# A change to a kernel

A Trainium2 kernel in Tile. Each change is traced through the code before it is run; then its result is given, and at the end why.

## The inputs

From the reference program:

~~~python
D_MODEL = 2048
BATCH = 1
SEQ = 512
DEPTH = 2
N_MIXERS = 2
N_FOX = (DEPTH + 1) // 2
N_RWKV = DEPTH // 2
FOX_HEAD_DIM = 64
FOX_HEADS = D_MODEL // FOX_HEAD_DIM
Q_BLOCK = 128
RWKV_HEAD_DIM = 64
RWKV_HEADS = D_MODEL // RWKV_HEAD_DIM
DECAY_LORA = max(32, int(round(1.8 * math.sqrt(D_MODEL) / 32)) * 32)
ICLR_LORA = max(32, int(round(1.8 * math.sqrt(D_MODEL) / 32)) * 32)
VRES_LORA = max(32, int(round(1.3 * math.sqrt(D_MODEL) / 32)) * 32)
N_SHIFT_MIX = 6
NORM_EPS = 1e-6
LNX_EPS = 64e-5
kernel_name = "fox_rwkv7_interleaved_adaln_trunk"
_drawn_inputs = setup_inputs
def setup_inputs(seed: int = 0) -> dict:
    key = jax.random.key(seed)
    ks = iter(jax.random.split(key, 40))
    D, H = D_MODEL, FOX_HEADS
    def nrm(shape, scale):
        return jax.random.normal(next(ks), shape, jnp.float32) * scale
    def uni(shape, lo, hi):
        return jax.random.uniform(next(ks), shape, jnp.float32, minval=lo, maxval=hi)
    return {
        "x": nrm((BATCH, SEQ, D), 1.0),
        "c": nrm((BATCH, D), 1.0),
        "norm_w": 1.0 + nrm((DEPTH, D), 0.02),
        "w_mod": nrm((DEPTH, D, 3 * D), D ** -0.5),
        "b_mod": nrm((DEPTH, 3 * D), 0.02),
        "fox_w_in": nrm((N_FOX, D, 4 * D + H), D ** -0.5),
        "fox_b_f": uni((N_FOX, H), 1.0, 4.0),
        "fox_q_norm_w": 1.0 + nrm((N_FOX, FOX_HEAD_DIM), 0.02),
        "fox_k_norm_w": 1.0 + nrm((N_FOX, FOX_HEAD_DIM), 0.02),
        "fox_w_out": nrm((N_FOX, D, D), D ** -0.5),
        "rwkv_mu": uni((N_RWKV, N_SHIFT_MIX, D), 0.0, 1.0),
        "rwkv_w_in": nrm((N_RWKV, 4, D, D), D ** -0.5),
        "rwkv_w0": uni((N_RWKV, D), -6.0, -1.0),
        "rwkv_w1": nrm((N_RWKV, D, DECAY_LORA), D ** -0.5),
        "rwkv_w2": nrm((N_RWKV, DECAY_LORA, D), 0.5 * DECAY_LORA ** -0.5),
        "rwkv_a0": nrm((N_RWKV, D), 0.1),
        "rwkv_a1": nrm((N_RWKV, D, ICLR_LORA), D ** -0.5),
        "rwkv_a2": nrm((N_RWKV, ICLR_LORA, D), 0.5 * ICLR_LORA ** -0.5),
        "rwkv_v0": nrm((N_RWKV, D), 0.1),
        "rwkv_v1": nrm((N_RWKV, D, VRES_LORA), D ** -0.5),
        "rwkv_v2": nrm((N_RWKV, VRES_LORA, D), 0.5 * VRES_LORA ** -0.5),
        "rwkv_k_k": 0.85 + nrm((N_RWKV, D), 0.02),
        "rwkv_k_a": 1.0 + nrm((N_RWKV, D), 0.02),
        "rwkv_r_k": nrm((N_RWKV, RWKV_HEADS, RWKV_HEAD_DIM), 0.1),
        "rwkv_lnx_w": 1.0 + nrm((N_RWKV, D), 0.02),
        "rwkv_lnx_b": nrm((N_RWKV, D), 0.02),
        "rwkv_w_out": nrm((N_RWKV, D, D), D ** -0.5),
    }
def setup_inputs(seed=0):
    import zlib
    import numpy as np
    out = dict(_drawn_inputs(seed))
    spreads = {}
    factors = {'norm_w': 3.114,
     'fox_q_norm_w': 8.0,
     'fox_k_norm_w': 8.0,
     'rwkv_a0': 3.169,
     'rwkv_v0': 2.924,
     'rwkv_lnx_w': 40.631,
     'rwkv_lnx_b': 39.123,
     'rwkv_k_k': 4.902,
     'rwkv_k_a': 2.676}
    for name, (base, spread) in spreads.items():
        noise = np.random.default_rng([zlib.crc32(name.encode()), seed]).standard_normal(out[name].shape)
        drawn = base * np.exp(spread * noise) if base else spread * noise
        out[name] = __import__('jax').numpy.asarray(drawn.astype(out[name].dtype))
    for name, factor in factors.items():
        out[name] = (out[name] * factor).astype(out[name].dtype)
    return out
~~~

## The kernel

This version passes the check below. Parts that the changes do not touch are left out, as marked.

~~~python
from contextlib import ExitStack, contextmanager
from heapq import heappop, heappush
import numpy as np
import concourse.bass as bass
import concourse.tile as tile
from concourse import mybir
from concourse.masks import make_identity
F = mybir.dt.float32
R = mybir.dt.float32r
AF = mybir.ActivationFunctionType
OP = mybir.AluOpType
AX = mybir.AxisListType
PSUM = bass.MemoryType.PSUM
DRAM = bass.MemoryType.DRAM
P = 128
T = 512
D = 2048
KT = D // P
H = 32
DH = 64
C = 64
NCH = T // C
LW, LA_, LV = 96, 96, 64
NS0 = 32 + 6 * P
NS1 = 6 * P
NL = LW + LA_ + LV
EDEC = float(np.exp(-0.5))
LN2 = float(np.log(2.0))
V_NW, V_BM, V_MU = 0, 2, 8
V_W0, V_A0, V_V0, V_KK, V_KA, V_RK, V_LW, V_LB = 14, 15, 16, 17, 18, 19, 20, 21
NV = 22
def wtiles(w):
    n = w.shape[1] // P
    return np.ascontiguousarray(w.reshape(KT, P, n, P).transpose(2, 1, 0, 3))
def lay(x, c, norm_w, w_mod, b_mod, fox_w_in, fox_b_f, fox_q_norm_w, fox_k_norm_w,
# ... lines 36 to 60 left out
    o["qkw"] = ac(np.stack([np.tile(fox_q_norm_w[0], 2), np.tile(fox_k_norm_w[0], 2)], 1))
    o["bf"] = ac(fox_b_f.T)
    return {k: ac(v, dtype=np.float32) for k, v in o.items()}
class InOrder:
    def __init__(self, tc, engine):
        self.tc, self.engine, self.on, self.last = tc, engine, False, None
    def __getattr__(self, name):
        f = getattr(self.engine, name)
        def issue(*a, **k):
            with ExitStack() as s:
                if self.on and self.last is not None:
                    s.enter_context(self.tc.issue_after(self.last.ins))
                self.last = f(*a, **k)
            return self.last
        return issue
    @contextmanager
    def behind(self):
        on, self.on = self.on, True
        yield
        self.on = on
class Flow:
    def __init__(self):
        self.u, self.n, self.heap = 0, 0, []
    def start(self, at, task):
        self.n += 1
        heappush(self.heap, (at, self.n, task))
    def tick(self):
        while self.heap and self.heap[0][0] <= self.u:
            at, _, task = heappop(self.heap)
            d = next(task, None)
            if d is not None:
                self.start(at + d, task)
        self.u += 1
    def drain(self):
        while self.heap:
            self.tick()
def body(ctx, tc, a, out, dbg=None, stop=0):
    nc = tc.nc
    pe, act, dve, pool, sp = (InOrder(tc, e) for e in (nc.tensor, nc.scalar, nc.vector,
                                                       nc.gpsimd, nc.sync))
    dbg = dbg or {}
    cp = ctx.enter_context(tc.tile_pool(name="cp", bufs=1))
    wp = ctx.enter_context(tc.tile_pool(name="wp", bufs=3))
# ... lines 104 to 106 left out
    def act_pool(name, bufs):
        ast.close()
        cur["a"] = ast.enter_context(tc.tile_pool(name=name, bufs=bufs, side="right",
                                                   reuse_waits="tile"))
    pst = ExitStack()
    ctx.callback(pst.close)
    def psum(name, **tags):
        pst.close()
        cur["p"] = pst.enter_context(tc.tile_pool(name=name, bufs=1, space=PSUM,
                                                  reuse_waits="tile"))
        cur["t"] = tags
        assert sum(tags.values()) <= 8
    dr = ctx.enter_context(tc.tile_pool(name="dr", bufs=1, space=DRAM))
    def bank(tag, bufs=None):
        return cur["p"].tile([P, T], F, tag=tag, bufs=cur["t"][tag], name=tag)
    vecs = cp.tile([P, NV, KT], F, name="vecs")
    sp.dma_start(vecs, a["vecs"])
    qkw = cp.tile([P, 2], F, name="qkw")
    sp.dma_start(qkw, a["qkw"])
    bf = cp.tile([32, 1], F, name="bf")
    sp.dma_start(bf, a["bf"])
    ident = cp.tile([P, P], F, name="ident")
    make_identity(nc, ident)
    blk = cp.tile([P, P], F, name="blk")
# ... lines 131 to 133 left out
    onesD = cp.tile([P, P], F, name="onesD")
    pool.memset(onesD, 1.0 / D)
    eps = cp.tile([P, 1], F, name="eps")
    pool.memset(eps, 1e-6)
    one = cp.tile([P, 1], F, name="one")
    pool.memset(one, 1.0)
    qwn = cp.tile([P, 1], F, name="qwn")
    pool.tensor_scalar(qwn, qkw[:, 0:1], DH ** -0.5, None, op0=OP.mult)
    bsc = cp.tile([P, 2, KT], F, name="bsc")
    for l in range(2):
        pool.tensor_scalar(bsc[:, l, :], vecs[:, V_BM + 3 * l + 1, :], 1.0, None, op0=OP.add)
    omu = cp.tile([P, 6, KT], F, name="omu")
    pool.tensor_scalar(omu, vecs[:, V_MU:V_MU + 6, :], -1.0, 1.0, op0=OP.mult, op1=OP.add)
    mraw = cp.tile([P, 6, KT], F, name="mraw")
    shift = cp.tile([P, 2, KT], F, name="shift")
    scale = cp.tile([P, 2, KT], F, name="scale")
    gate = cp.tile([P, 2, KT], F, name="gate")
    lneps = cp.tile([P, 1], F, name="lneps")
    pool.memset(lneps, 64e-5)
    lnb = cp.tile([P, 1], F, name="lnb")
    pool.memset(lnb, 10.0 * LN2)
    rmask = cp.tile([P, NCH, C], F, name="rmask")
    pool.memset(rmask, 1.0)
    pool.memset(rmask[:, :, 0:1], 0.0)
    center = cp.tile([P, P], F, name="center")
    pool.tensor_tensor(out=center, in0=ident, in1=blk, op=OP.subtract)
    mk = cp.tile([P, 2, C], F, name="mk")
# ... lines 161 to 166 left out
    vfT = dr.tile([KT, P, T], F, name="vfT")
    x1d = dr.tile([KT, P, T], F, name="x1d")
    qrow = dr.tile([2, H, T], F, name="qrow")
    krow = dr.tile([2, H, T], F, name="krow")
    h1d = dr.tile([KT, P, T + 1], F, name="h1d")
    eId = dr.tile([KT, P, NCH * (C + 1)], F, name="eId")
    atd = dr.tile([KT, P, NCH, C], F, name="atd")
    bkd = dr.tile([KT, P, 2, NCH, C], F, name="bkd")
    qtd = dr.tile([KT, P, NCH, C], F, name="qtd")
    mld = dr.tile([4, P, 32, 32], F, name="mld")
    qld = dr.tile([4, P, 32, 32], F, name="qld")
    kTd = dr.tile([KT, P, T], F, name="kTd")
    ipd = dr.tile([KT, P, T], F, name="ipd")
    aad = dr.tile([KT, P, T], F, name="aad")
    svd = dr.tile([KT, P, T], F, name="svd")
    rTd = dr.tile([KT, P, T], F, name="rTd")
    vvd = dr.tile([KT, P, T], F, name="vvd")
    vtd = dr.tile([KT, T, P], F, name="vtd")
    ypd = dr.tile([KT, P, T], F, name="ypd")
    gd = dr.tile([KT, P, T], F, name="gd")
    def act_hi(hi, src):
        act.activation(hi, src, AF.Copy)
    def split(hi, lo, src):
        act_hi(hi, src)
        dve.tensor_tensor(out=lo, in0=src, in1=hi, op=OP.subtract)
    def new_act(k):
        hi = cur["a"].tile([P, T], R, tag="hi", name="hi")
        lo = cur["a"].tile([P, T], R, tag="lo", name="lo")
        return hi, lo
    def wload(src, nk, m, tag="", pool_=None, bufs=None):
        q = pool_ or wp
        raw = q.tile([P, nk, m], F, tag="raw" + tag, name="raw", bufs=bufs or (2 if q is wp else None))
        sp.dma_start(raw, src)
        hi = q.tile([P, nk, m], R, tag="whi" + tag, name="whi", bufs=bufs)
        lo = q.tile([P, nk, m], R, tag="wlo" + tag, name="wlo", bufs=bufs)
        split(hi, lo, raw)
        return hi, lo
    def mm3(o, w, k, x, first, last, m0=0, m1=P):
        wh, wl = w
        xh, xl = x
        pe.matmul(o, wh[:, k, m0:m1], xh, start=first, stop=False)
        pe.matmul(o, wl[:, k, m0:m1], xh, start=False, stop=False)
        pe.matmul(o, wh[:, k, m0:m1], xl, start=False, stop=last)
    def proj(src, A):
        o = bank("pj")
        for h in range(2):
            w = wload(src[:, 8 * h:8 * h + 8, :], 8, P)
            for k in range(8):
                mm3(o, w, k, A[8 * h + k], h == 0 and k == 0, h == 1 and k == 7)
        return o
    def mod_unit(mp, cb, l, part, t):
        w = mp.tile([P, D], F, tag="wm", name="wm")
# ... lines 219 to 232 left out
    def silu_c(mp):
        cb = mp.tile([P, D], F, name="cb", bufs=1)
        sp.dma_start(cb, a["c"].broadcast_to([P, D]))
        i = act.activation(cb, cb, AF.Silu)
        return cb, i
    def table(name, after):
        with tc.issue_after(after.ins):
            i = act.preload_act_table_set(name)
        return tc.issue_after(i.ins)
    def mix(q, hp, n, k, to):
        m = q.tile([P, T], F, tag="m", name="m")
        act.activation(m, hp[:, 1:], AF.Copy, scale=omu[:, n, k:k + 1])
        dve.scalar_tensor_tensor(out=m, in0=hp[:, 0:T], scalar=vecs[:, V_MU + n, k:k + 1],
                                 in1=m, op0=OP.mult, op1=OP.add)
        split(to[0], to[1], m)
    def rstd_of(q, src, e, ev, tag, refine=True, bufs=None):
        r = q.tile([P, T], F, tag=tag, name=tag, bufs=bufs)
        act.activation(r, src, AF.Ln, bias=e)
        act.activation(r, r, AF.Exp, scale=-0.5)
        if refine:
            u = q.tile([P, T], F, tag=tag + "u", name=tag + "u")
            dve.scalar_tensor_tensor(out=u, in0=src, scalar=ev, in1=r, op0=OP.add, op1=OP.mult)
            dve.scalar_tensor_tensor(out=u, in0=u, scalar=-0.5, in1=r, op0=OP.mult, op1=OP.mult)
            dve.scalar_tensor_tensor(out=r, in0=u, scalar=1.5, in1=r, op0=OP.add, op1=OP.mult)
        return r
    A = []
    act_pool("ap0", 16)
    psum("ps0", pj=3, ss=1, S=2, tr=1, pv=1)
    with ExitStack() as s0:
        rp = s0.enter_context(tc.tile_pool(name="rp0", bufs=1, reuse_waits="tile"))
        with tc.tile_pool(name="st0", bufs=2, reuse_waits="tile") as q, tc.tile_pool(name="mod0", bufs=2, reuse_waits="tile") as mp:
# ... lines 264 to 267 left out
            for k in range(KT):
                x = rp.tile([P, T], F, tag=f"r{k}", name=f"x{k}")
                sp.dma_start(x, a["xT"][k])
                xs.append(x)
                sq = q.tile([P, T], F, tag="sq", name="sq")
# ... lines 273 to 278 left out
            for k in range(KT):
# ... lines 280 to 282 left out
                xn = q.tile([P, T], F, tag="xn", name="xn")
# ... lines 284 to 290 left out
        og = [rp.tile([P, T], F, tag=f"r{k}", name=f"og{k}") for k in range(KT)]
        def gates(fp, q):
            u = q.tile([32, T], F, tag="u", name="u", bufs=1)
            act.activation(u, fp[0:32], AF.Identity, bias=bf)
            e = q.tile([32, T], F, tag="e", name="e", bufs=1)
# ... lines 296 to 298 left out
            lf = q.tile([32, T], F, tag="lf", name="lf", bufs=1)
            dve.scalar_tensor_tensor(out=lf, in0=u, scalar=0.0, in1=e, op0=OP.min,
                                     op1=OP.subtract)
            on = q.tile([32, T], F, tag="on", name="on", bufs=1)
            pool.memset(on, 1.0)
            cum = q.tile([32, T], F, tag="cum", name="cum", bufs=1)
            dve.tensor_tensor_scan(out=cum, data0=on, data1=lf, initial=0.0, op0=OP.mult,
                                   op1=OP.add)
            ncum = q.tile([32, T], F, tag="ncum", name="ncum", bufs=1)
# ... lines 308 to 312 left out
        with tc.tile_pool(name="fg", bufs=1, reuse_waits="tile") as q:
            gates(st[0], q)
        with tc.tile_pool(name="at", bufs=2, reuse_waits="tile") as q:
            cmask = q.tile([P, T], F, name="cmask", bufs=1)
# ... lines 317 to 319 left out
            def qknorm(o, wcol, rows, j, tag):
                sq = q.tile([P, T], F, tag="sq", name="sq")
# ... lines 322 to 325 left out
                t = q.tile([66, 2, T], F, tag=tag, name=tag)
# ... lines 327 to 332 left out
            def values(o, j):
                vT = q.tile([P, T], F, tag="vT", name="vT")
                act.activation(vT, o, AF.Copy)
                sp.dma_start(vfT[j], vT)
                tr = bank("tr")
                for i in range(4):
                    pe.transpose(tr[:, i * P:(i + 1) * P], vT[:, i * P:(i + 1) * P], ident)
                v = q.tile([P, 4, P], F, tag="vt", name="vt")
                dve.tensor_copy(v, tr.rearrange("p (i c) -> p i c", i=4))
                return v
            def attend(j, qa, ka, v):
                pT = []
                for h in range(2):
                    pr = q.tile([P, 10 * P], F, tag="pr", name="pr")
                    off = [0, 1, 3, 6]
                    for i in range(4):
                        n = P * (i + 1)
                        S = bank("S")
                        pe.matmul(S[:, :n], qa[:, h, i * P:(i + 1) * P], ka[:, h, :n],
                                  start=True, stop=True)
                        Sm = q.tile([P, T], F, tag="Sm", name="Sm")
                        mx = q.tile([P, 3], F, tag="mx", name="mx", bufs=4)
# ... lines 355 to 362 left out
                        rc = q.tile([P, 1], F, tag="rc", name="rc", bufs=4)
# ... lines 364 to 366 left out
                    for b in range(4):
# ... lines 368 to 372 left out
                        t = q.tile([P, m], F, tag=f"pT{h}{b}", name="pT", bufs=1)
# ... lines 374 to 397 left out
        with tc.tile_pool(name="oz", bufs=2, reuse_waits="tile") as q, tc.tile_pool(name="mod1", bufs=2, reuse_waits="tile") as mp:
            cb, _ = silu_c(mp)
            for j in range(KT):
# ... lines 401 to 403 left out
                z = q.tile([P, T], F, tag="z", name="z")
                act.activation(z, o, AF.Silu)
                dve.tensor_tensor(out=og[j], in0=og[j], in1=z, op=OP.mult)
            G = []
# ... lines 408 to 410 left out
            acc = q.tile([P, T], F, name="acc", bufs=1)
            for j in range(KT):
                mod_unit(mp, cb, 1, 0, j)
                mod_unit(mp, cb, 1, 2, j)
                xr = q.tile([P, T], F, tag="xr", name="xr")
                sp.dma_start(xr, a["xT"][j])
                o = proj(a["wo0"][j], G)
                x = rp.tile([P, T], F, tag=f"r{j}", name=f"x1{j}")
# ... lines 419 to 426 left out
                else:
                    sq = q.tile([P, T], F, tag="sq", name="sq")
# ... lines 429 to 437 left out
        A = []
        ks = [bank(t) for t in ("pj", "pj", "x", "x", "S", "S")]
        with tc.tile_pool(name="st1", bufs=2, reuse_waits="tile") as q:
            for k in range(KT):
                xn = q.tile([P, T], F, tag="xn", name="xn")
                dve.tensor_tensor(out=xn, in0=x1[k], in1=rstd1, op=OP.mult)
                hp = q.tile([P, T + 1], F, tag="hp", name="hp")
# ... lines 445 to 453 left out
    def col(v, j):
        return vecs[:, v, j:j + 1]
    def load(q, src, tag, shape=(P, T), bufs=None):
        t = q.tile(list(shape), F, tag=tag, name=tag, bufs=bufs)
        sp.dma_start(t, src)
        return t
    def c3(t):
        return t.rearrange("p (c t) -> p c t", c=NCH)
    fl = Flow()
    NK = KT - len(ks)
    UV = NK * KT
    UR = UV + KT * KT
    UZ = UR + KT * KT
    UO = UZ + KT * KT
    UE = UO + KT * KT
    mq = ctx.enter_context(tc.tile_pool(name="mq", bufs=2, reuse_waits="tile"))
    pools = ExitStack()
    ctx.callback(pools.close)
    q = pools.enter_context(tc.tile_pool(name="kq", bufs=2, reuse_waits="tile"))
    tables = ExitStack()
    ctx.callback(tables.close)
    def mixed(n, to, k):
        hp = load(mq, h1d[k], "hp", (P, T + 1), bufs=5)
        yield 3
        to.append(new_act(k))
        m = mq.tile([P, T], F, tag="m", name="m", bufs=3)
        act.activation(m, hp[:, 1:], AF.Copy, scale=omu[:, n, k:k + 1])
        yield 0.6
        dve.scalar_tensor_tensor(out=m, in0=hp[:, 0:T], scalar=vecs[:, V_MU + n, k:k + 1],
                                 in1=m, op0=OP.mult, op1=OP.add)
        yield 0.6
        act_hi(to[k][0], m)
        yield 0.6
        dve.tensor_tensor(out=to[k][1], in0=m, in1=to[k][0], op=OP.subtract)
    def keep(j, o):
        t = mq.tile([P, T], F, tag="z", name="kt")
        act.activation(t, o, AF.Copy)
        yield 1.5
        sp.dma_start(kTd[j], t)
    lspan = ((0, LW), (LW, LW + LA_), (LW + LA_, NL))
    lb, la = [], []
    def lora_k(q, k):
        if k == 0:
            lb.extend(bank(t) for t in "SSy")
        hp = load(mq, h1d[k], "hp", (P, T + 1), bufs=5)
        raw = load(q, a["lora"][k], "rawl", (P, NL))
        yield 4
        wh = q.tile([P, 1, NL], R, tag="whl", name="whl")
        wl = q.tile([P, 1, NL], R, tag="wll", name="wll")
        act_hi(wh[:, 0], raw)
        ns = (1, 4, 3)
        ms = [q.tile([P, T], F, tag=f"m{n}", name="m", bufs=1) for n in ns]
        ts = [tuple(q.tile([P, T], R, tag=f"m{x}{n}", name="m" + x) for x in "hl") for n in ns]
        for i in range(6):
            if i == 1:
                dve.tensor_tensor(out=wl[:, 0], in0=raw, in1=wh[:, 0], op=OP.subtract)
            if i < 3:
                act.activation(ms[i], hp[:, 1:], AF.Copy, scale=omu[:, ns[i], k:k + 1])
            if 1 <= i < 4:
                dve.scalar_tensor_tensor(out=ms[i - 1], in0=hp[:, 0:T],
                                         scalar=vecs[:, V_MU + ns[i - 1], k:k + 1],
                                         in1=ms[i - 1], op0=OP.mult, op1=OP.add)
            if 2 <= i < 5:
                act_hi(ts[i - 2][0], ms[i - 2])
            if 3 <= i:
                dve.tensor_tensor(out=ts[i - 3][1], in0=ms[i - 3], in1=ts[i - 3][0],
                                  op=OP.subtract)
            yield 0.6
        yield 1
        for t, o, (m0, m1) in zip(ts, lb, lspan):
            mm3(o[0:m1 - m0, :], (wh, wl), 0, t, k == 0, k == KT - 1, m0, m1)
            yield 1
    def lora_act(q):
        for o, (m0, m1), fn, nm in zip(lb, lspan, (AF.Tanh, AF.Copy, AF.Copy), "wav"):
            t = q.tile([m1 - m0, T], F, tag="t", name="t", bufs=1)
            act.activation(t, o[0:m1 - m0], fn)
            h = q.tile([m1 - m0, T], R, tag=nm + "h", name=nm + "h", bufs=1)
            l = q.tile([m1 - m0, T], R, tag=nm + "l", name=nm + "l", bufs=1)
            split(h, l, t)
            la.append((h, l))
        yield 0
    def lora_up(q, j, n):
        s = slice(j * P, (j + 1) * P)
        nm, rows, v = (("w2", LW, V_W0), ("a2", LA_, V_A0), ("v2", LV, V_V0))[n]
        raw = load(q, a[nm][:, s], "w2r", (rows, P), bufs=6)
        wh = q.tile([rows, P], R, tag="w2h", name="w2h", bufs=6)
        wl = q.tile([rows, P], R, tag="w2l", name="w2l", bufs=6)
        yield 4
        act_hi(wh, raw)
        yield 1
        dve.tensor_tensor(out=wl, in0=raw, in1=wh, op=OP.subtract)
        yield 1
        x = la[n]
        o = bank("x")
        pe.matmul(o, wh, x[0], start=True, stop=False)
        pe.matmul(o, wl, x[0], start=False, stop=False)
        pe.matmul(o, wh, x[1], start=False, stop=True)
        t = q.tile([P, T], F, tag="sig", name="sig", bufs=3)
        yield 0.7
        i = act.activation(t, o, AF.Sigmoid, bias=col(v, j))
        if n == 0:
            yield 0.8
            ip = q.tile([P, T], F, tag="ip", name="ip")
            dve.tensor_tensor_scan(out=ip, data0=rmask.rearrange("p c t -> p (c t)"),
                                   data1=t, initial=0.0, op0=OP.mult, op1=OP.add)
            t = ip
        yield 1.5
        sp.dma_start((ipd, aad, svd)[n][j], t)
        if (j, n) == (KT - 1, 2):
            tables.enter_context(table("natural_log_exp_and_others", i))
    def values(j, o):
        sv = load(vq, svd[j], "sv", bufs=1)
        vv = load(vq, vfT[j], "vf")
        yield LEAD + 0.5
        dve.tensor_tensor(out=vv, in0=vv, in1=o, op=OP.subtract)
        yield 0.7
        dve.tensor_tensor(out=vv, in0=vv, in1=sv, op=OP.mult)
        yield 0.7
        dve.tensor_tensor(out=vv, in0=vv, in1=o, op=OP.add)
        yield 3
        sp.dma_start(vvd[j], vv)
        tr = bank("y")
        for i in range(4):
            pe.transpose(tr[:, i * P:(i + 1) * P], vv[:, i * P:(i + 1) * P], ident)
        yield 1
        vt = vq.tile([P, 4, P], F, tag="vt", name="vt", bufs=1)
        act.activation(vt, tr.rearrange("p (i c) -> p i c", i=4), AF.Copy)
        yield 2.5
        sp.dma_start(vtd[j].rearrange("(i p) c -> p i c", i=4), vt)
    gabs, eIs = {}, []
    def keys(q, j):
        ip = load(q, ipd[j], "ip", bufs=2)
        kt = load(q, kTd[j], "kt", bufs=2)
        aa = load(q, aad[j], "aa", bufs=2)
        yield 5
        sq = q.tile([P, T], F, tag="sq", name="sq")
        act.activation(sq, kt, AF.Square, scale=col(V_KK, j))
        eI = eIs[0]
        act.activation(eI[:, :, 1:], c3(ip), AF.Exp, scale=-EDEC)
        yield 1
        eN = q.tile([P, NCH, C], F, tag="eN", name="eN")
        act.activation(eN, c3(ip), AF.Exp, scale=EDEC)
        yield 2
        ss = bank("y")
        pe.matmul(ss, blk, sq, start=True, stop=True)
        yield 1
        sp.dma_start(eId[j], eI.rearrange("p c t -> p (c t)"))
        t = q.tile([P, T], F, tag="t", name="t")
        dve.tensor_scalar(t, ss, 1e-24 / DH, None, op0=OP.max)
        yield 1
        act.activation(t, t, AF.Ln, scale=2.0 ** 26)
        act.activation(t, t, AF.Exp, scale=-0.5, bias=lnb)
        yield 2
        kk = q.tile([P, NCH, C], F, tag="kk", name="kk")
        dve.scalar_tensor_tensor(out=kk, in0=c3(kt), scalar=col(V_KK, j), in1=c3(t),
                                 op0=OP.mult, op1=OP.mult)
        at = q.tile([P, NCH, C], F, tag="at", name="at", bufs=2)
# ... lines 611 to 614 left out
        bk = q.tile([P, 2, NCH, C], F, tag="bk", name="bk")
        dve.tensor_tensor(out=kk, in0=kk, in1=c3(aa), op=OP.mult)
        yield 0.7
        dve.tensor_tensor(out=bk[:, 0], in0=kk, in1=eN, op=OP.mult)
# ... lines 619 to 623 left out
        yield 0.7
        dve.tensor_tensor(out=bk[:, 1], in0=kk, in1=eN, op=OP.mult)
        yield 1
        sp.dma_start(atd[j], at)
        gab = q.tile([P, 2, 4, C], F, tag="gab", name="gab", bufs=10)
        for h in range(2):
# ... lines 630 to 642 left out
        yield 1.5
        sp.dma_start(bkd[j], bk)
# ... lines 645 to 651 left out
        if j % 4 == 3:
            fl.start(fl.u + 1, invert(q, j // 4))
            for i in range(4):
                fl.start(fl.u + INV + 7 * i, inverse(q, j - 3 + i))
    def invert(q, grp):
        m = q.tile([P, 32, 32], F, tag="lane", name="lane")
        pool.dma_start(m, mld[grp])
        for s in range(1, 31):
            n = 31 - s
            t = q.tile([P, s, n], F, tag="lt", name="lt")
            pool.tensor_tensor(out=t, in0=m[:, 0:s, s:s + 1].broadcast_to([P, s, n]),
                               in1=m[:, s:s + 1, s + 1:].broadcast_to([P, s, n]),
                               op=OP.mult)
            pool.tensor_tensor(out=m[:, 0:s, s + 1:], in0=m[:, 0:s, s + 1:], in1=t,
                               op=OP.add)
        pool.affine_select(out=m, in_=m, pattern=[[-1, 32], [1, 32]],
                           compare_op=OP.is_ge, fill=0.0, base=-1, channel_multiplier=0)
        pool.memset(m.rearrange("p s t -> p (s t)")[:, 0:1024:33], 1.0)
        pool.dma_start(qld[grp], m)
        yield 0
    def inverse(q, j):
        gab = gabs.pop(j)
        qt = q.tile([P, NCH, C], F, tag="qt", name="qt", bufs=5)
        ga = gab.rearrange("p h c t -> p (h c) t")
        RS = (slice(0, 32), slice(32, 64)), (slice(64, 96), slice(96, 128))
        for top, low in RS:
            dve.memset(qt[low, :, 0:32], 0.0)
        yield 1.5
        for p in range(2):
            for b in range(2):
                l = 32 * (j % 4) + 16 * p + 8 * b
                sp.dma_start(qt[RS[p][b], :, 32 * b:32 * b + 32],
                             qld[j // 4, l:l + 8].rearrange("c s t -> s c t"))
        yield 9
        t11 = q.tile([P, NCH, 32], F, tag="t11", name="t11", bufs=2)
        for top, low in RS:
            dve.transpose(t11[top], qt[top, :, 0:32])
            yield 0.5
        yield 2
        u = bank("x")
        us = q.tile([P, NCH, 32], F, tag="us", name="us", bufs=2)
        for p, (top, low) in enumerate(RS):
            for c in range(NCH):
                pe.matmul(u[low, c * 32:c * 32 + 32], ga[top, c, 32:64], t11[top, c, :],
                          start=True, stop=True, tile_position=(64 * p, 64 * p + 32))
            yield 0.5
            act.activation(us[low], u[low, 0:256].rearrange("p (c t) -> p c t", c=NCH),
                           AF.Copy)
            yield 0.5
        yield 1.5
        x = bank("x")
        for p, (top, low) in enumerate(RS):
            for c in range(NCH):
                pe.matmul(x[top, c * 32:c * 32 + 32], us[low, c, :], qt[low, c, 32:64],
                          start=True, stop=True, tile_position=(64 * p + 32, 64 * p))
            yield 0.5
            act.activation(qt[top, :, 32:64], x[top, 0:256].rearrange(
                "p (c t) -> p c t", c=NCH), AF.Copy)
            yield 0.5
        yield 1.5
        for p in range(2):
            for h in range(2):
                sp.dma_start(qtd[j, 64 * h:64 * h + 64, p::2, :],
                             qt[64 * p:64 * p + 64, 4 * h:4 * h + 4, :])
    HS = (slice(0, 64), slice(64, 128))
    OS = (slice(64, 128), slice(0, 64))
    QP, GP, staged, yd = [], [], {}, set()
    def stage(q, j):
        L = [q.tile([P, NCH, 2, C], F, tag=f"L{h}", name=f"L{h}", bufs=2) for h in range(2)]
        SV = [q.tile([P, NCH, C], F, tag=f"SV{h}", name=f"SV{h}", bufs=2)
              for h in range(2)]
        qp, gp = QP[j % 2], GP[j % 2]
        bk = q.tile([P, NCH, 2, C], F, tag="bk", name="bk", bufs=2)
        eI = q.tile([P, NCH, C + 1], F, tag="eI", name="eI", bufs=2)
# ... lines 726 to 738 left out
        dec = q.tile([P, NCH], F, tag="dec", name="dec", bufs=2)
        pool.tensor_copy(dec, eI[:, :, C])
        rv = c3(rt)
        prk = q.tile([P, NCH, C], F, tag="sq", name="prk", bufs=2)
# ... lines 743 to 753 left out
        bv = q.tile([P, T], F, tag="bv", name="bv", bufs=2)
# ... lines 755 to 757 left out
        for cc in range(2):
            for h in range(2):
# ... lines 760 to 766 left out
                yield 0.6
                g3 = g.rearrange("p (c n) -> p c n", c=4)
                dve.tensor_tensor(
                    out=L[h][t, 4 * cc:4 * cc + 4].rearrange("p c a t -> p c (a t)"),
                    in0=g3[t], in1=mk[t].rearrange("p a t -> p (a t)").unsqueeze(
                        1).broadcast_to([64, 4, P]), op=OP.mult)
                dve.tensor_tensor(out=gp[h][s, 4 * cc:4 * cc + 4], in0=g3[s, :, C:],
                                  in1=mk[s, 1:2, :].broadcast_to([64, 4, C]), op=OP.mult)
# ... lines 775 to 780 left out
        for h in range(2):
# ... lines 782 to 786 left out
            t = q.tile([P, NCH, C], F, tag=f"tok{h}", name="tok", bufs=2)
# ... lines 788 to 791 left out
        staged[j] = L, SV, qp, gp, dec, bv, tok
    def chain(q, j):
        L, SV, qp, gp, dec, bv, tok = staged.pop(j)
        y = bank("y")
        for c in range(NCH):
# ... lines 797 to 801 left out
            xs = q.tile([P, C], F, tag="xs", name="xs", bufs=3)
# ... lines 803 to 830 left out
        ys = q.tile([P, T], F, tag="ys", name="ys")
# ... lines 832 to 837 left out
        dc = q.tile([P, T], F, tag="ys", name="dc")
        sq = q.tile([P, T], F, tag="sq", name="sq", bufs=2)
# ... lines 840 to 853 left out
        sp.dma_start(ypd[j], dc)
        yd.add(j)
    def recept(j, o):
        yield LEAD + 0.3
        t = mq.tile([P, T], F, tag="z", name="r")
        act.activation(t, o, AF.Copy)
        yield 1.5
        sp.dma_start(rTd[j], t)
    def gated(j, o):
        yield LEAD - 4
        assert j in yd
        yp = load(mq, ypd[j], "yp", bufs=1)
        yield 4.3
        z = mq.tile([P, T], F, tag="z", name="z")
        act.activation(z, o, AF.Silu)
        yield 1
        dve.tensor_tensor(out=z, in0=z, in1=yp, op=OP.mult)
        yield 1
        if j < KT - 1:
            sp.dma_start(gd[j], z)
        else:
            yield from halve(j, z)
    def halve(k, g):
        G.append(new_act(k))
        act_hi(G[k][0], g)
        yield 0.6
        dve.tensor_tensor(out=G[k][1], in0=g, in1=G[k][0], op=OP.subtract)
    def gated_act(k):
        g = load(mq, gd[k], "hp", bufs=5)
        yield 3
        yield from halve(k, g)
    def output(j, o):
        x = load(mq, x1d[j], "m", bufs=3)
        yield LEAD + 0.3
        dve.scalar_tensor_tensor(out=x, in0=o, scalar=gate[:, 1, j:j + 1], in1=x,
                                 op0=OP.mult, op1=OP.add)
        sp.dma_start(out[j], x)
    def kept(j, o):
        yield LEAD + 0.3
        yield from keep(j, o)
    LEAD = 6
    HOP = 1.16
    INV, KEY = 54, 12.5
    PAIR = 28
    U_LORA, U_UP, U_KEYS = 1, 75, 121
    def open_keys():
        nonlocal vq
        pools.close()
        kp = pools.enter_context(tc.tile_pool(name="kp", bufs=1, reuse_waits="tile"))
        vq = pools.enter_context(tc.tile_pool(name="vp", bufs=2, reuse_waits="tile"))
        eIs.append(kp.tile([P, NCH, C + 1], F, name="eI"))
        pool.memset(eIs[0][:, :, 0:1], 1.0)
        for j in range(KT):
            fl.start(fl.u + KEY * j, keys(kp, j))
        yield 0
    def open_pairs():
        pools.close()
        rk = pools.enter_context(tc.tile_pool(name="rk", bufs=1, reuse_waits="tile"))
        for i in range(2):
            QP.append([rk.tile([P, NCH, C], F, name=f"QP{i}{h}") for h in range(2)])
            GP.append([rk.tile([P, NCH, C], F, name=f"GP{i}{h}") for h in range(2)])
            for h in range(2):
                pool.memset(QP[i][h][OS[h]], 0.0)
                pool.memset(GP[i][h][OS[h]], 0.0)
        for j in range(KT):
            fl.start(UR + (49 + PAIR * (j - 1) if j else 21), stage(rk, j))
            fl.start(UR + 49.5 + PAIR * j, chain(rk, j))
        yield 0
    vq = None
    for j, o in enumerate(ks):
        fl.start(0, keep(j, o))
    for k in range(KT):
        fl.start(U_LORA + 4 * k, lora_k(q, k))
    fl.start(U_LORA + 4 * KT + 9, lora_act(q))
    for j in range(KT):
        for n in range(3):
            fl.start(U_UP + 0.75 * (3 * j + n), lora_up(q, j, n))
    fl.start(U_KEYS, open_keys())
    fl.start(UR + 21, open_pairs())
    Av, Ar, Az, G = [], [], [], []
    for k in range(KT):
        for u, n, to in ((UV, 3, Av), (UR, 0, Ar), (UZ, 5, Az)):
            fl.start(u - 17 + k, mixed(n, to, k))
        if k < KT - 1:
            fl.start(UO - 17 + k, gated_act(k))
    tiles = [(a["wk1"][j], A, kept, j) for j in range(KT - NK, KT)]
    tiles += [(a["wv1"][j], Av, values, j) for j in range(KT)]
    tiles += [(a["wr"][j], Ar, recept, j) for j in range(KT)]
# ... lines 942 to 944 left out
    ws = {}
    def fetch(i):
        raw = wp.tile([P, 8, P], F, tag="raw", name="raw", bufs=2)
        sp.dma_start(raw, halves[i])
        yield 5
        hi = wp.tile([P, 8, P], R, tag="whi", name="whi")
        lo = wp.tile([P, 8, P], R, tag="wlo", name="wlo")
        act_hi(hi, raw)
        yield 1.5
        for k in (0, 4):
            dve.tensor_tensor(out=lo[:, k:k + 4], in0=raw[:, k:k + 4], in1=hi[:, k:k + 4],
                              op=OP.subtract)
            yield 0.6
        ws[i] = hi, lo
    for i in range(2):
        for _ in fetch(i):
            pass
    for e in (pe, act, dve, sp):
        e.on = True
    for i in range(2, len(halves)):
        fl.start(8 * (i - 2), fetch(i))
    for i, (src, acts, done, j) in enumerate(tiles):
        o = bank("pj")
        fl.start(KT * (i + 1) - LEAD, done(j, o))
        for k in range(KT):
            fl.tick()
            mm3(o, ws[2 * i + k // 8], k % 8, acts[k], k == 0, k == KT - 1)
    fl.drain()
def build(nc, arrays, dbg=(), stop=0):
    a = {k: nc.dram_tensor("in_" + k, v.shape, mybir.dt.from_np(v.dtype),
                           kind="ExternalInput").ap() for k, v in arrays.items()}
    out = nc.dram_tensor("out_0_dram", (KT, P, T), F, kind="ExternalOutput").ap()
    d = {k: nc.dram_tensor("dbg_" + k, s, F, kind="ExternalOutput").ap() for k, s in dbg}
    with tile.TileContext(nc) as tc, ExitStack() as ctx:
        body(ctx, tc, a, out, d, stop)
    return out
def kernel(**inputs):
    import concourse.bacc as bacc
    from concourse.bass_utils import run_bass_kernel_spmd
    arrays = lay(**{k: np.asarray(v) for k, v in inputs.items()})
    nc = bacc.Bacc("TRN2", target_bir_lowering=False, num_devices=1)
    build(nc, arrays)
    r = run_bass_kernel_spmd(nc, [{"in_" + k: v for k, v in arrays.items()}], core_ids=[0])
    o = r.results[0]["out_0_dram"]
    return np.ascontiguousarray(o.reshape(D, T).T)[None]
~~~

## The check

Each version is built for the chip and then run in the instruction-level simulator with its race detector on. The run must end, and the outputs must be finite and agree with the reference within bounds. A version can fail by a data race, a semaphore race, a deadlock, NaN or inf, wrong values, a read of memory that it has not written, or a refusal by the build. The simulator fills memory that was never written with NaN and refuses most reads of bytes that still belong to an earlier tile. Tile gives a tile its slot at its first write; tiles of one tag take their slots in the order in which the code first writes them, while other ready work may be reordered; a deadlock over slots is found when the kernel is built.

## Change 1, to the kernel above

~~~diff
--- before.py
+++ after.py
@@ -63,7 +63,7 @@
     return {k: ac(v, dtype=np.float32) for k, v in o.items()}
 class InOrder:
     def __init__(self, tc, engine):
-        self.tc, self.engine, self.on, self.last = tc, engine, False, None
+        self.tc, self.engine, self.on, self.last, self.clock = tc, engine, False, None, None
     def __getattr__(self, name):
         f = getattr(self.engine, name)
         def issue(*a, **k):
@@ -71,6 +71,11 @@
                 if self.on and self.last is not None:
                     s.enter_context(self.tc.issue_after(self.last.ins))
                 self.last = f(*a, **k)
+            if self.clock and name in ("matmul", "transpose"):
+                o, n = a[0], 1
+                for d in o.shape[1:]:
+                    n *= d
+                self.clock.t += (1 if a[2].dtype == R else 4) * n * o.shape[0] / P / 2400
             return self.last
         return issue
     @contextmanager
@@ -80,20 +85,20 @@
         self.on = on
 class Flow:
     def __init__(self):
-        self.u, self.n, self.heap = 0, 0, []
+        self.t, self.n, self.heap = 0, 0, []
     def start(self, at, task):
         self.n += 1
         heappush(self.heap, (at, self.n, task))
-    def tick(self):
-        while self.heap and self.heap[0][0] <= self.u:
+    def run(self):
+        while self.heap and self.heap[0][0] <= self.t:
             at, _, task = heappop(self.heap)
             d = next(task, None)
             if d is not None:
-                self.start(at + d, task)
-        self.u += 1
+                self.start(max(at, self.t - 0.8) + d, task)
     def drain(self):
         while self.heap:
-            self.tick()
+            self.t = max(self.t, self.heap[0][0])
+            self.run()
 def body(ctx, tc, a, out, dbg=None, stop=0):
     nc = tc.nc
     pe, act, dve, pool, sp = (InOrder(tc, e) for e in (nc.tensor, nc.scalar, nc.vector,
@@ -472,6 +477,11 @@
     q = pools.enter_context(tc.tile_pool(name="kq", bufs=2, reuse_waits="tile"))
     tables = ExitStack()
     ctx.callback(tables.close)
+    LEAD = 6
+    ends, ups, vd, qd, rd, yd, zd = (set() for _ in range(7))
+    def until(i):
+        while i not in ends:
+            yield 0.2
     def mixed(n, to, k):
         hp = load(mq, h1d[k], "hp", (P, T + 1), bufs=5)
         yield 3
@@ -523,6 +533,8 @@
         for t, o, (m0, m1) in zip(ts, lb, lspan):
             mm3(o[0:m1 - m0, :], (wh, wl), 0, t, k == 0, k == KT - 1, m0, m1)
             yield 1
+        if k == KT - 1:
+            lb.append(None)
     def lora_act(q):
         for o, (m0, m1), fn, nm in zip(lb, lspan, (AF.Tanh, AF.Copy, AF.Copy), "wav"):
             t = q.tile([m1 - m0, T], F, tag="t", name="t", bufs=1)
@@ -531,7 +543,6 @@
             l = q.tile([m1 - m0, T], R, tag=nm + "l", name=nm + "l", bufs=1)
             split(h, l, t)
             la.append((h, l))
-        yield 0
     def lora_up(q, j, n):
         s = slice(j * P, (j + 1) * P)
         nm, rows, v = (("w2", LW, V_W0), ("a2", LA_, V_A0), ("v2", LV, V_V0))[n]
@@ -559,12 +570,13 @@
             t = ip
         yield 1.5
         sp.dma_start((ipd, aad, svd)[n][j], t)
+        ups.add((j, n))
         if (j, n) == (KT - 1, 2):
             tables.enter_context(table("natural_log_exp_and_others", i))
     def values(j, o):
         sv = load(vq, svd[j], "sv", bufs=1)
         vv = load(vq, vfT[j], "vf")
-        yield LEAD + 0.5
+        yield from until(NK + j)
         dve.tensor_tensor(out=vv, in0=vv, in1=o, op=OP.subtract)
         yield 0.7
         dve.tensor_tensor(out=vv, in0=vv, in1=sv, op=OP.mult)
@@ -580,6 +592,7 @@
         act.activation(vt, tr.rearrange("p (i c) -> p i c", i=4), AF.Copy)
         yield 2.5
         sp.dma_start(vtd[j].rearrange("(i p) c -> p i c", i=4), vt)
+        vd.add(j)
     gabs, eIs = {}, []
     def keys(q, j):
         ip = load(q, ipd[j], "ip", bufs=2)
@@ -590,10 +603,7 @@
         act.activation(sq, kt, AF.Square, scale=col(V_KK, j))
         eI = eIs[0]
         act.activation(eI[:, :, 1:], c3(ip), AF.Exp, scale=-EDEC)
-        yield 1
-        eN = q.tile([P, NCH, C], F, tag="eN", name="eN")
-        act.activation(eN, c3(ip), AF.Exp, scale=EDEC)
-        yield 2
+        yield 2.5
         ss = bank("y")
         pe.matmul(ss, blk, sq, start=True, stop=True)
         yield 1
@@ -603,6 +613,8 @@
         yield 1
         act.activation(t, t, AF.Ln, scale=2.0 ** 26)
         act.activation(t, t, AF.Exp, scale=-0.5, bias=lnb)
+        eN = q.tile([P, NCH, C], F, tag="eN", name="eN")
+        act.activation(eN, c3(ip), AF.Exp, scale=EDEC)
         yield 2
         kk = q.tile([P, NCH, C], F, tag="kk", name="kk")
         dve.scalar_tensor_tensor(out=kk, in0=c3(kt), scalar=col(V_KK, j), in1=c3(t),
@@ -625,6 +637,7 @@
         dve.tensor_tensor(out=bk[:, 1], in0=kk, in1=eN, op=OP.mult)
         yield 1
         sp.dma_start(atd[j], at)
+        sp.dma_start(bkd[j], bk)
         gab = q.tile([P, 2, 4, C], F, tag="gab", name="gab", bufs=10)
         for h in range(2):
             s = slice(64 * h, 64 * h + 64)
@@ -641,7 +654,6 @@
             yield 0.7
         gabs[j] = gab
         yield 1.5
-        sp.dma_start(bkd[j], bk)
         for p in range(2):
             for b in range(2):
                 r = 64 * p + 32 * b
@@ -650,9 +662,9 @@
                              gab[r:r + 32, :, :, 32 * b:32 * b + 32].rearrange(
                                  "s h c t -> s (h c) t"))
         if j % 4 == 3:
-            fl.start(fl.u + 1, invert(q, j // 4))
+            fl.start(fl.t + 1, invert(q, j // 4))
             for i in range(4):
-                fl.start(fl.u + INV + 7 * i, inverse(q, j - 3 + i))
+                fl.start(fl.t + INV + 5 * i, inverse(q, j - 3 + i))
     def invert(q, grp):
         m = q.tile([P, 32, 32], F, tag="lane", name="lane")
         pool.dma_start(m, mld[grp])
@@ -713,9 +725,10 @@
             for h in range(2):
                 sp.dma_start(qtd[j, 64 * h:64 * h + 64, p::2, :],
                              qt[64 * p:64 * p + 64, 4 * h:4 * h + 4, :])
+        qd.add(j)
     HS = (slice(0, 64), slice(64, 128))
     OS = (slice(64, 128), slice(0, 64))
-    QP, GP, staged, yd = [], [], {}, set()
+    QP, GP, staged = [], [], {}
     def stage(q, j):
         L = [q.tile([P, NCH, 2, C], F, tag=f"L{h}", name=f"L{h}", bufs=2) for h in range(2)]
         SV = [q.tile([P, NCH, C], F, tag=f"SV{h}", name=f"SV{h}", bufs=2)
@@ -766,12 +779,16 @@
                               start=True, stop=True)
                 yield 0.6
                 g3 = g.rearrange("p (c n) -> p c n", c=4)
-                dve.tensor_tensor(
-                    out=L[h][t, 4 * cc:4 * cc + 4].rearrange("p c a t -> p c (a t)"),
-                    in0=g3[t], in1=mk[t].rearrange("p a t -> p (a t)").unsqueeze(
-                        1).broadcast_to([64, 4, P]), op=OP.mult)
-                dve.tensor_tensor(out=gp[h][s, 4 * cc:4 * cc + 4], in0=g3[s, :, C:],
-                                  in1=mk[s, 1:2, :].broadcast_to([64, 4, C]), op=OP.mult)
+                Lm = L[h][t, 4 * cc:4 * cc + 4]
+                act.activation(Lm.rearrange("p c a t -> p c (a t)"), g3[t], AF.Copy)
+                Gm = gp[h][s, 4 * cc:4 * cc + 4]
+                act.activation(Gm, g3[s, :, C:], AF.Copy)
+                pool.affine_select(out=Lm, in_=Lm, pattern=[[0, 4], [1, 2], [1, C]],
+                                   compare_op=OP.is_ge, fill=0.0, base=-1,
+                                   channel_multiplier=-1)
+                pool.affine_select(out=Gm, in_=Gm, pattern=[[0, 4], [1, C]],
+                                   compare_op=OP.is_ge, fill=0.0, base=0,
+                                   channel_multiplier=-1)
                 yield 0.9
         for i in range(2):
             pool.tensor_tensor(out=bk[:, :, i, :], in0=bk[:, :, i, :],
@@ -854,24 +871,29 @@
         sp.dma_start(ypd[j], dc)
         yd.add(j)
     def recept(j, o):
-        yield LEAD + 0.3
+        yield from until(NK + KT + j)
         t = mq.tile([P, T], F, tag="z", name="r")
         act.activation(t, o, AF.Copy)
         yield 1.5
         sp.dma_start(rTd[j], t)
+        rd.add(j)
     def gated(j, o):
-        yield LEAD - 4
-        assert j in yd
-        yp = load(mq, ypd[j], "yp", bufs=1)
-        yield 4.3
+        yield from until(NK + 2 * KT + j)
         z = mq.tile([P, T], F, tag="z", name="z")
         act.activation(z, o, AF.Silu)
+        while j not in yd:
+            yield 0.2
+        yp = load(mq, ypd[j], "yp", bufs=1)
+        yield 4
         yield 1
         dve.tensor_tensor(out=z, in0=z, in1=yp, op=OP.mult)
         yield 1
-        if j < KT - 1:
+        if j < KT - 2:
             sp.dma_start(gd[j], z)
+            zd.add(j)
         else:
+            while len(G) < j:
+                yield 0.2
             yield from halve(j, z)
     def halve(k, g):
         G.append(new_act(k))
@@ -879,34 +901,52 @@
         yield 0.6
         dve.tensor_tensor(out=G[k][1], in0=g, in1=G[k][0], op=OP.subtract)
     def gated_act(k):
+        while k not in zd:
+            yield 0.2
         g = load(mq, gd[k], "hp", bufs=5)
         yield 3
         yield from halve(k, g)
     def output(j, o):
         x = load(mq, x1d[j], "m", bufs=3)
-        yield LEAD + 0.3
+        yield from until(NK + 3 * KT + j)
         dve.scalar_tensor_tensor(out=x, in0=o, scalar=gate[:, 1, j:j + 1], in1=x,
                                  op0=OP.mult, op1=OP.add)
         sp.dma_start(out[j], x)
     def kept(j, o):
-        yield LEAD + 0.3
+        yield from until(j - KT + NK)
         yield from keep(j, o)
-    LEAD = 6
-    HOP = 1.16
-    INV, KEY = 54, 12.5
-    PAIR = 28
-    U_LORA, U_UP, U_KEYS = 1, 75, 121
-    def open_keys():
+    HOP, PAIR = 1.1, 27.2
+    INV, KEY = 50, 9.8
+    def side(q):
         nonlocal vq
+        for j, o in enumerate(ks):
+            fl.start(0, keep(j, o))
+        for k in range(KT):
+            fl.start(fl.t, lora_k(q, k))
+            yield 4.4
+        while len(lb) < 4:
+            yield 0.2
+        yield 0.5
+        lora_act(q)
+        yield 2
+        for j in range(KT):
+            for n in range(3):
+                fl.start(fl.t, lora_up(q, j, n))
+                yield 0.95
+        while len(ups) < 3 * KT:
+            yield 0.2
         pools.close()
         kp = pools.enter_context(tc.tile_pool(name="kp", bufs=1, reuse_waits="tile"))
         vq = pools.enter_context(tc.tile_pool(name="vp", bufs=2, reuse_waits="tile"))
         eIs.append(kp.tile([P, NCH, C + 1], F, name="eI"))
         pool.memset(eIs[0][:, :, 0:1], 1.0)
         for j in range(KT):
-            fl.start(fl.u + KEY * j, keys(kp, j))
-        yield 0
-    def open_pairs():
+            if "v" in dbg:
+                print("keys", j, fl.t, len(ends))
+            fl.start(fl.t, keys(kp, j))
+            yield KEY
+        while len(vd) < KT or len(qd) < KT or not rd:
+            yield 0.2
         pools.close()
         rk = pools.enter_context(tc.tile_pool(name="rk", bufs=1, reuse_waits="tile"))
         for i in range(2):
@@ -915,27 +955,26 @@
             for h in range(2):
                 pool.memset(QP[i][h][OS[h]], 0.0)
                 pool.memset(GP[i][h][OS[h]], 0.0)
+        fl.start(fl.t, stage(rk, 0))
         for j in range(KT):
-            fl.start(UR + (49 + PAIR * (j - 1) if j else 21), stage(rk, j))
-            fl.start(UR + 49.5 + PAIR * j, chain(rk, j))
-        yield 0
+            while j not in staged:
+                yield 0.2
+            t = fl.t
+            if "v" in dbg:
+                print("chain", j, t, len(ends))
+            fl.start(t, chain(rk, j))
+            if j < KT - 1:
+                fl.start(t + 0.3, stage(rk, j + 1))
+            yield PAIR
     vq = None
-    for j, o in enumerate(ks):
-        fl.start(0, keep(j, o))
-    for k in range(KT):
-        fl.start(U_LORA + 4 * k, lora_k(q, k))
-    fl.start(U_LORA + 4 * KT + 9, lora_act(q))
-    for j in range(KT):
-        for n in range(3):
-            fl.start(U_UP + 0.75 * (3 * j + n), lora_up(q, j, n))
-    fl.start(U_KEYS, open_keys())
-    fl.start(UR + 21, open_pairs())
+    fl.start(0, side(q))
     Av, Ar, Az, G = [], [], [], []
+    at = [[] for _ in range(UE)]
     for k in range(KT):
         for u, n, to in ((UV, 3, Av), (UR, 0, Ar), (UZ, 5, Az)):
-            fl.start(u - 17 + k, mixed(n, to, k))
-        if k < KT - 1:
-            fl.start(UO - 17 + k, gated_act(k))
+            at[u - 17 + k].append(mixed(n, to, k))
+        if k < KT - 2:
+            at[UO - 17 + k].append(gated_act(k))
     tiles = [(a["wk1"][j], A, kept, j) for j in range(KT - NK, KT)]
     tiles += [(a["wv1"][j], Av, values, j) for j in range(KT)]
     tiles += [(a["wr"][j], Ar, recept, j) for j in range(KT)]
@@ -962,13 +1001,20 @@
     for e in (pe, act, dve, sp):
         e.on = True
     for i in range(2, len(halves)):
-        fl.start(8 * (i - 2), fetch(i))
+        at[8 * (i - 2)].append(fetch(i))
+    pe.clock = fl
     for i, (src, acts, done, j) in enumerate(tiles):
         o = bank("pj")
-        fl.start(KT * (i + 1) - LEAD, done(j, o))
+        at[KT * (i + 1) - LEAD].append(done(j, o))
         for k in range(KT):
-            fl.tick()
+            for t in at[KT * i + k]:
+                fl.start(fl.t, t)
+            fl.run()
+            while len(acts) <= k or 2 * i + k // 8 not in ws:
+                fl.t += 0.2
+                fl.run()
             mm3(o, ws[2 * i + k // 8], k % 8, acts[k], k == 0, k == KT - 1)
+        ends.add(i)
     fl.drain()
 def build(nc, arrays, dbg=(), stop=0):
     a = {k: nc.dram_tensor("in_" + k, v.shape, mybir.dt.from_np(v.dtype),
~~~

### Trace

1. Hunks in order.
- `InOrder`: a `clock`; each PE matmul or transpose adds to `fl.t`.
- `Flow`: `u` becomes `t`; `run` replaces `tick`; a task restarts at `max(at, t-0.8)+d`.
- New sets `ends, ups, vd, qd, rd, zd`, with `yd` moved beside them; `until(i)`.
- `lora_k` appends `None` to `lb`; `lora_act` becomes a plain function; `lora_up` fills `ups`.
- `values`: waits `until(NK+j)`; fills `vd`.
- `keys`: the `eN` write moves later; the `bkd` store moves before `gab`; `fl.t` offsets.
- `inverse` fills `qd`.
- `stage`: DVE mask multiplies become ACT copies from PSUM `g3` plus Pool `affine_select` on `L`, `gp`.
- `recept`, `output`, `kept` use `until`.
- `gated`: tag `z` (pool `mq`) is written before waiting on `yd`; j=14,15 go to `halve`.
- `side` merges the starters and pool switches.
- Main loop: `at[]` table, a stall loop, `ends.add(i)`.

2. Indices. `ks` has 6 banks, so NK=10, UV=160, UR=416, UZ=672, UO=928, UE=1184, and there are 74 tiles. Is `at` indexed in range? The largest index is `KT*74-6`=1178, below 1184. `kept` j=6..15 waits on tile j-6=0..9; `values` on 10+j; `recept` on 26+j; `gated` on 42+j; `output` on 58+j. These match the tile order printed and implied by UZ and UO. `ends.add(i)` follows the 16 `mm3`, so every read of `o` is written after its last matmul.

3. Clock. One R matmul of [128,512] adds 512/2400=0.213; `mm3` adds 0.64; a tile adds 10.24 plus side matmuls. An fp32 [128,512] matmul adds 0.853.

4. Is `vq` set before `values(0)` starts at step 170? The projection alone has then given 170×0.64=108.8. `lora_k` adds 16×3×512×256/128/2400=20.5. The 48 `lora_up` add 48×0.64=30.7. Total 160 if all have been issued. In `side`: `lora_k(15)` starts at 66 and needs 4+3.6+1+3=11.6, so about 78; +2.5 gives 80.5; the last `lora_up` starts at 80.5+47×0.95=125 and needs 8.2, so about 134. At t=134 the step is near (134-51)/0.64=130, well before 170. `vq` exists and all `svd` stores are written first. `zip(lb, lspan, ...)` stops at three, so `None` is never read.

5. New operands in `stage`. ACT reads PSUM `g3` and writes fp32 SBUF; Pool touches only `Lm` and `Gm` in SBUF, as required by the Trainium skill, "PSUM — Partial Sum Buffer", which gives GpSimd no PSUM access. `Lm` keeps `a + col - p - 1 >= 0`: col>p for a=0, col>=p for a=1; `Gm` keeps col>=p. Lines 161 to 166, which fill `mk`, are left out, so equality with `mk` is not established, nor how p is counted for partitions 64..127. These selects share the in-order Pool queue with `invert`, but `side` opens `rk` only after `len(qd)==KT`, so no `invert` remains ahead of them.

6. `keys`. `eN` is written before both `bk[:, 0]` and `bk[:, 1]` products, and `bkd` is stored after the second. Lines 630 to 642 are left out. In `kp` (bufs=1), `keys(j+1)` starts 9.8 later and first writes `sq` at 14.8, `t` near 18.3 and `eN` near 19.3 on the time base of `keys(j)`. The last printed reader of `eN` in `keys(j)` is near 11.5+0.7+0.7 plus hidden yields. The `bk` write of j+1 is near 22; the hidden `gab` loop of j reads `bk` from about 15. No printed line breaks the order.

7. `stage(j)` against `rd`. `side` waits only for a non-empty `rd`. Keys start near 134, the last at 134+147=281, plus about 20, plus `INV+15`=65, plus about 24 for `inverse`: `qd` is full near t=390. Side PE time by then is 51 plus keys, inverse and transposes. `inverse` adds 32 matmuls × 4×32×32/128/2400=0.43 each j, `values` 0.853 each, `keys` 0.853 plus the hidden ones, roughly 2: in total about 7+14+30=51. The projection has about 290, which is step 450, inside tile 28. `rd` then holds 0 and about 1; `recept` delivers one per tile, faster than `PAIR`=27.2, so `rTd[j]` is stored before `stage(j)`.

8. Does `chain` keep up with `gated`? `chain(0)` starts about 26 after `stage(0)`, near t=410; `chain(j)` near 410+27.2j; `yd.add(j)` about one chain length later, near 440+27.2j. Tile 41 ends at step 672, 222 steps after step 450, which is 142 of projection time. The side matmuls per pair are in hidden lines; let them be s per 27.2. Tile duration is then 10.24×27.2/(27.2-s). With s=8, a tile takes 14.5 and tile 42 ends near 390+ (238×0.64)×1.42=606, when `yd` holds about j≤6. `gated(j)` writes `z` at 606+14.5j; `yd` has j at 440+27.2j. They cross at j≈13; for j=14 the write is at 809 and `yd` at 821; for j=15, 824 against 848. With s=5 a tile takes 12.5, the write is at 577+12.5j, and the crossing is at j≈9, with the lag growing 14.7 per j. Nothing in the main loop holds tiles 42..57 back: they need only `Az` and `ws`.

9. What a lag does to tag `z`. `mq` has bufs=2 and `z` takes that default. `gated(j)` holds its `z` from `act.activation(z, o, AF.Silu)` until `sp.dma_start(gd[j], z)`, which is at least 4+1+1=6 after `yd` has j. If `gated(j+2)` writes Silu before that store is written, three `z` tiles are live. The third Silu needs the slot of `z_j`; `act.on` is True, so every later ACT instruction is chained behind it by `issue_after`. The release of `z_j` needs `dve.tensor_tensor(out=z, in0=z, in1=yp)` and the store, written later. Those stand in chained DVE and SP queues behind `chain`/`stage` work that consumes ACT results written after the blocked Silu, for instance the new `act.activation(Lm..., g3[t], AF.Copy)`. That is a cycle. The condition is lag(j)+6 > two tile times, for j≤13. With s=5: j=11 gives write 714, `yd` 739, store 745; Silu of j=13 at 739.5 comes first, so the cycle forms. With s=8: j=13 has lag near 0, store at 800, Silu of j=15 at 824, so there is no cycle. The result turns on s and on the chain length, both in lines left out.

10. Tail. `gated_act(k)` starts at step 911+k and waits on `zd`; the `yp` slot (bufs=1) orders loads. `halve` appends by arrival: `gated_act` k=0..13 start 0.64 or more apart in order, and late ones follow `zd` order; `while len(G) < j` orders 14 and 15. Tag `hi`/`lo` has 17 slots here: for k≥1 `G[k]` needs the slot of `Az[k-1]`, freed by step 911+k of tile 57. `gated_act(k)` writes at start+3, about step 916+k. If the clock jumps through side matmuls it still needs under one step; the margin holds. For j=14, `z_14` is held until `len(G)`=14, and `z_15` takes the other slot, with no third user. `output` loads on tag `m` (bufs=3) occur one per tile.

11. Weighing. Steps 2, 4, 6, 7 and 10 close. The mask equality of step 5 is open and would give wrong values only at run time. The slot cycle of step 9 is met first, at build. The earlier code guarded it with `assert j in yd` and a total chain span of 28×16=448 steps; the new span is 435 time units against 0.64 per step plus side time, which is about 480 to 550 steps from step 480, ending past UO=928. The chains therefore finish after the last gate tile, and `gated` no longer loads `yp` first but claims `z` first. The forecast is a deadlock over the two `z` slots found by the build, with a pass possible if the hidden PE time per pair is large.

Verdict before the run: it deadlocks (chance of passing: 36 in 100).

### Result

The version deadlocked.

~~~text
DeadlockException: Deadlock detected!
Tile m_11586 (needed by I-11587, InstActivation from kernel.py::73) is waiting for a slot of tag 'm' (without tag= or offset=, a tile's tag is its name) of pool 'mq' (bufs=3); all of that tag's slots are held by m_11552, m_11561, m_11577.
If the tiles on a line above must be live at the same time, raise bufs= for their tag or give some of them another tag.
  line 1032, in kernel: build(nc, arrays)
  line 1024, in build: with tile.TileContext(nc) as tc, ExitStack() as ctx:
~~~

## Trying a fix

The activation I-11587 needs `m_11586`, a fourth tile of tag `m` in `mq`; `m_11552`, `m_11561` and `m_11577` hold the 3 slots. The close names fit four successive `mixed` tasks. Each holds `m` for three yields, 0.6 + 0.6 + 0.6 = 1.8. They used to start 1 unit apart; now one step of 3 matmuls adds 0.64, so the third next write is nominally only 1.92 later. `self.start(max(at, self.t - 0.8) + d, task)` erases that margin: after a clock jump an older task is postponed at its next yield, while a newer write keeps its earlier time. The newer `m` write then stands in the chained ACT queue before the older `act_hi`, which must run before its slot frees. The repair tried here bounds live tiles whatever the clock does. A completion count inside `mixed` does this without larger `bufs` or moving the append that the main loop tests.

~~~diff
--- before.py
+++ after.py
@@ -480,4 +480,5 @@
     LEAD = 6
     ends, ups, vd, qd, rd, yd, zd = (set() for _ in range(7))
+    md = {3: 0, 0: 0, 5: 0}
     def until(i):
         while i not in ends:
@@ -487,4 +488,6 @@
         yield 3
         to.append(new_act(k))
+        while md[n] < k - 2:
+            yield 0.2
         m = mq.tile([P, T], F, tag="m", name="m", bufs=3)
         act.activation(m, hp[:, 1:], AF.Copy, scale=omu[:, n, k:k + 1])
@@ -496,4 +499,5 @@
         yield 0.6
         dve.tensor_tensor(out=to[k][1], in0=m, in1=to[k][0], op=OP.subtract)
+        md[n] += 1
     def keep(j, o):
         t = mq.tile([P, T], F, tag="z", name="kt")
~~~

Task k writes `m` only after k - 2 tasks of its block have written their last reader, so at most 3 tiles are live in any order. The wait delays some halves slightly, but they start 17 steps before use, about 10.9 units against 4.8. The `hp` loads may run ahead of their readers. The larger risk is the two `z` slots of step 9, which this fault could have hidden, as well as the unproved masks. Chance of passing: 57 in 100.

The patched version passed the check.

The pass confirms that the count in `mixed` removes the deadlock, and that neither the `z` slots nor the masks fail the check; the patched version was not run on a chip. It does not show which clock jump or block was at fault. The patch cures the fault and keeps the change. `to.append(new_act(k))` still stands before the new wait, so the main loop's test `len(acts) <= k` does not show that `hi` and `lo` have been written; that still rests on the 17 steps of lead. `eN` and `bk` in `keys`, with one slot each, still rest on time alone.

## Why change 1 failed

The rule comes from the code and the message. With `e.on = True`, `issue_after` chains each of `pe`, `act`, `dve` and `sp`, so a reader written on `act` behind an activation that waits for a slot cannot run, and its tile cannot free that slot. Before the change `mixed` started once per unit and restarted at `at + d`, so with a life of 1.8 two tiles were live at most. After it the starts can be 0.64 apart, and `max(at, self.t - 0.8) + d` can put an older task's readers behind a newer task's write of `m`, so that a fourth tile is asked for while three are live.

On a chip. The build stops while the instructions are being ordered, so no program exists and nothing reaches a chip.

The trace in hindsight. The outcome was reached by a wrong cause: steps 9 and 11 blamed tag `z` in `gated`. Step 11, "The slot cycle of step 9 is met first", is false; the build stops on tag `m`. The patched version leaves `gated` unchanged and passes, so no `z` cycle forms there.

Step 3 had the new spacing, 0.64 per `mm3`, and step 1 the restart rule, but neither was set against the life of `m` in `mixed`. Step 10 counted only the `output` loads on that tag. Steps 7 to 9 rested on guessed PE time in left-out lines, and step 6 partly on left-out lines. The patched version leaves `keys` as the change wrote it, so its pass bears out the order of step 6 for the check, though not its margins. The mask doubt of step 5 is settled for the simulator: the patched version keeps those `affine_select` lines.

To carry over. When a change alters the clock or restart rule that decides the order in which interleaved tasks are written onto engines chained by `issue_after`, recount the live tiles of every tag, in unchanged tasks too: tile life against the new start spacing, including clock jumps, compared with `bufs`.
